# A change to a kernel

A Trainium2 kernel in raw Bass. Each change is traced through the code before it is run; then its result is given, and at the end why.

## The inputs

From the reference program:

~~~python
D_MODEL = 2048
BATCH = 1
SEQ = 512
DEPTH = 1
D_PLE = 256
RMS_EPS = 1e-6
POOL_WINDOWS = (2, 4, 8, 16)
N_POOL_GROUPS = 4
POOL_GROUP_DIM = 128
D_POOL = N_POOL_GROUPS * POOL_GROUP_DIM
N_HEADS = 12
QK_NOPE_DIM = 128
QK_ROPE_DIM = 64
QK_HEAD_DIM = QK_NOPE_DIM + QK_ROPE_DIM
V_HEAD_DIM = 128
Q_LORA_RANK = 512
KV_LORA_RANK = 512
D_ATTN = N_HEADS * V_HEAD_DIM
ROPE_THETA = 10000.0
Q_BLOCK = 128
D_MIX = D_POOL + D_ATTN
D_IN = D_POOL + Q_LORA_RANK + KV_LORA_RANK + QK_ROPE_DIM
PEER_HEADS = 8
PEER_N_KEYS = 128
PEER_N_EXPERTS = PEER_N_KEYS * PEER_N_KEYS
PEER_TOPK = 16
PEER_HALF_DIM = 128
PEER_QUERY_DIM = 2 * PEER_HALF_DIM
PEER_TOKEN_CHUNK = 128
PEER_V_SCALE = 0.5
kernel_name = "hymba_pool_mla_peer_block"
_drawn_inputs = setup_inputs
def setup_inputs(seed: int = 0) -> dict:
    key = jax.random.key(seed)
    ks = jax.random.split(key, 24)
    f32 = jnp.float32
    nrm = lambda k, shape, sc: jax.random.normal(k, shape, f32) * sc
    gain = lambda k, shape: 1.0 + 0.02 * jax.random.normal(k, shape, f32)
    L = DEPTH
    return {
        "x": jax.random.normal(ks[0], (BATCH, SEQ, D_MODEL), f32),
        "p": jax.random.normal(ks[1], (DEPTH, BATCH, SEQ, D_PLE), f32),
        "positions": jnp.broadcast_to(jnp.arange(SEQ, dtype=jnp.int32), (BATCH, SEQ)),
        "mix_norm_g": gain(ks[2], (L, D_MODEL)),
        "w_in": nrm(ks[3], (L, D_MODEL, D_IN), D_MODEL ** -0.5),
        "pool_w": nrm(ks[4], (L, N_POOL_GROUPS, POOL_GROUP_DIM, POOL_GROUP_DIM), POOL_GROUP_DIM ** -0.5),
        "pool_scale": gain(ks[5], (L, D_POOL)),
        "q_norm_g": gain(ks[6], (L, Q_LORA_RANK)),
        "w_uq": nrm(ks[7], (L, Q_LORA_RANK, N_HEADS * QK_HEAD_DIM), Q_LORA_RANK ** -0.5),
        "kv_norm_g": gain(ks[8], (L, KV_LORA_RANK)),
        "w_ukv": nrm(ks[9], (L, KV_LORA_RANK, N_HEADS * (QK_NOPE_DIM + V_HEAD_DIM)), KV_LORA_RANK ** -0.5),
        "w_o": nrm(ks[10], (L, D_MIX, D_MODEL), D_MIX ** -0.5),
        "ffn_norm_g": gain(ks[11], (L, D_MODEL)),
        "peer_wq": nrm(ks[12], (L, D_MODEL, PEER_HEADS * PEER_QUERY_DIM), D_MODEL ** -0.5),
        "peer_sub_keys": nrm(ks[13], (L, PEER_HEADS, 2, PEER_N_KEYS, PEER_HALF_DIM), PEER_HALF_DIM ** -0.5),
        "peer_u": nrm(ks[14], (L, PEER_N_EXPERTS, D_MODEL), D_MODEL ** -0.5),
        "peer_v": nrm(ks[15], (L, PEER_N_EXPERTS, D_MODEL), PEER_V_SCALE),
        "ple_norm_g": gain(ks[16], (L, D_MODEL)),
        "ple_w_gate": nrm(ks[17], (L, D_MODEL, D_MODEL), D_MODEL ** -0.5),
        "ple_w_proj": nrm(ks[18], (L, D_PLE, D_MODEL), D_PLE ** -0.5),
        "final_norm_g": gain(ks[19], (D_MODEL,)),
    }
def setup_inputs(seed=0):
    import zlib
    import numpy as np
    out = dict(_drawn_inputs(seed))
    spreads = {}
    factors = {'pool_scale': 18.488,
     'q_norm_g': 5.738,
     'kv_norm_g': 4.477,
     'ple_norm_g': 64.0,
     'final_norm_g': 8.472,
     'ffn_norm_g': 5.907}
    for name, (base, spread) in spreads.items():
        noise = np.random.default_rng([zlib.crc32(name.encode()), seed]).standard_normal(out[name].shape)
        drawn = base * np.exp(spread * noise) if base else spread * noise
        out[name] = __import__('jax').numpy.asarray(drawn.astype(out[name].dtype))
    for name, factor in factors.items():
        out[name] = (out[name] * factor).astype(out[name].dtype)
    return out
~~~

## The kernel

This version passes the check below. Parts that the changes do not touch are left out, as marked.

~~~python
from contextlib import ExitStack
import concourse.bass as bass
import numpy as np
from concourse import mybir
F32 = mybir.dt.float32
F32R = mybir.dt.float32r
BF16 = mybir.dt.bfloat16
U32 = mybir.dt.uint32
I32 = mybir.dt.int32
ALU = mybir.AluOpType
ACT = mybir.ActivationFunctionType
AX = mybir.AxisListType
P = 128
T = 512
D = 2048
DC = D // P
TC = T // P
# ... lines 18 to 23 left out
PH = 8
TOPK = 16
# ... lines 26 to 32 left out
TK = 42
# ... lines 34 to 52 left out
U_PEER = U_WQ + 2 * PH + N_GROUPS
PER_GROUP = 7
N_PEER = PER_GROUP * N_GROUPS
U_PROJ = U_PEER + N_PEER
U_AHEAD = U_PEER + 1 + PER_GROUP
N_AHEAD = U_PROJ - U_AHEAD
U_GATE = U_PROJ + 2
# ... lines 60 to 79 left out
def build_block(nc, x_t, p_t, positions, gains, consts, rope_cols, pool_inv, w_in, pool_w, w_head, w_v,
                w_o, w_q, keys, u_t, u_rows, v_t, v, w_proj, w_gate, out_t):
    ctx = ExitStack()
    with ctx:
# ... lines 84 to 86 left out
        def at(name, offset, shape, dtype=F32):
            return nc.alloc_sbuf_tensor_at(name, shape, dtype, offset=base + offset)
        K = 1024
# ... lines 90 to 93 left out
        h_at, one, two, rest = 40 * K, 72 * K, 136 * K, 200 * K
# ... lines 95 to 127 left out
        fold = at("fold", rest + 2 * K + 736, [P, TK])
# ... lines 129 to 135 left out
        sq_x = at("sq_x", two, [P, DC, T])
        x_acc = [at(f"x_acc{i}", two + (32 + 2 * i) * K, [P, T]) for i in range(4)]
        pos_i = at("pos_i", two + 54 * K, [P, T], I32)
        ang = at("ang", two + 50 * K, [P, T])
        turn = at("turn", two + 52 * K, [P, T])
        mask_f = at("mask_f", two + 44 * K, [P, P])
        l_hi = [at(f"l_hi{i}", two + 16 * K * i, [P, LC, T], F32R) for i in range(2)]
        l_lo = [at(f"l_lo{i}", two + 16 * K * i + 8 * K, [P, LC, T], F32R) for i in range(2)]
        sq_l = at("sq_l", two + 32 * K, [P, LC, T])
        rinv_l = at("rinv_l", two + 42 * K, [P, T])
        q_n = at("q_n", two + 32 * K, [P, T])
        q_r = at("q_r", two + 34 * K, [P, T])
        k_n = at("k_n", two + 36 * K, [P, T])
        v_h = [at(f"v_h{i}", two + (38 + 2 * i) * K, [P, TC, P]) for i in range(2)]
        prob_t = at("prob_t", two + 42 * K, [P, TC, T])
        prob = at("prob", two + 50 * K, [P, TC * (TC + 1) // 2, P])
        key_p = at("key_p", two + 55 * K, [P, T])
        key_r = at("key_r", two + 57 * K, [P, T])
        pool_wt = at("pool_wt", two + 59 * K, [P, 4, P])
        dup = at("dup", two + 61 * K, [P, P])
        k_all = at("k_all", one, [P, 2 * PH, NK])
        q_f = [at(f"q_f{i}", one + (8 + 2 * i) * K, [P, T]) for i in range(2)]
        s_f = [at(f"s_f{i}", one + (12 + 2 * i) * K, [P, TC, NK]) for i in range(2)]
        s_cut = at("s_cut", one + 16 * K, [P, TC, NK])
        carrier = at("carrier", one + 54 * K, [P, 1])
        cand = at("cand", one + 18 * K, [P, TC, PAIRS_ALL])
# ... lines 162 to 168 stand in the diff
        sel = [at(f"sel{i}", one + (42 + 2 * i) * K, [P, TC, PH, TOPK]) for i in range(3)]
        pair_e = at("pair_e", one + 59 * K, [P, 2, TOPK])
        cell = at("cell", rest + 18 * K + 832, [P, PH, TOPK], U32)
        put_gate = at("put_gate", rest + 19 * K + 320, [P, PH, TOPK])
        t_v = [at(f"t_v{i}", one + 48 * K + 256 * i, [P, TC, TOPK]) for i in range(2)]
        t_i = [at(f"t_i{i}", one + 49 * K + 256 * i, [P, TC, TOPK], U32) for i in range(2)]
        b_v = at("b_v", one + 50 * K, [P, TC, TOPK])
        b_pos = at("b_pos", one + 50 * K + 256, [P, TC, TOPK], U32)
        pos_hl = at("pos_hl", one + 51 * K, [P, 2, TC * TOPK], U32)
        b_exp = at("b_exp", one + 52 * K, [P, TC, TOPK])
        b_sum = at("b_sum", one + 52 * K + 256, [P, TC])
        b_inv = at("b_inv", one + 52 * K + 320, [P, TC])
        t_if = [at(f"t_if{i}", one + 53 * K + 256 * i, [P, TC, TOPK], BF16) for i in range(2)]
        hk_ij = at("hk_ij", one, [P, N_OH, 2 * OH, RUN], BF16)
        hk_g = at("hk_g", one + 3584, [P, N_OH, 3 * OH, RUN], BF16)
        hk_gate = at("hk_gate", one + 8960, [P, N_OH * OH])
        one_ij = [at(f"one_ij{i}", one + 9856 + 4 * K * i, [P, 2 * OH, NK // RUN, RUN], BF16) for i in range(2)]
        one_g = [at(f"one_g{i}", one + 9856 + 8 * K + 6 * K * i, [P, 3 * OH, NK // RUN, RUN], BF16) for i in range(2)]
        iota_b = at("iota_b", one + 9856 + 20 * K, [P, NK // RUN, RUN], BF16)
        g_blk = [at(f"g_blk{i}", one + (30 + 16 * i) * K, [P, NK, TB]) for i in range(2)]
        h_out = at("h_out", one + 62 * K, [P, TW])
        H = TW * 4
        row_at_one = 10 * H
        beside = [at(f"beside{i}", two + 32 * K * i, [P, DC, T]) for i in range(2)]
        a_hi = [at(f"a_hi{i}", one + H * i, [P, TW], F32R) for i in range(5)]
        a_lo = [at(f"a_lo{i}", one + (H * (5 + i) if i < 4 else row_at_one + 16 * K), [P, TW], F32R) for i in range(5)]
# ... lines 195 to 286 left out
        oh_ij = sem("oh_ij")
        g_done = sem("g_done")
        g_out = sem("g_out")
        g_first = sem("g_first")
        g_copied = sem("g_copied")
        g_stored = [sem(f"g_stored{i}") for i in range(2)]
        g_in = [sem(f"g_in{i}") for i in range(2)]
        e_scaled, e_gelu, e_gated, e_hi, e_ready = (
            sem(f"e_{n}") for n in ("scaled", "gelu", "gated", "hi", "ready"))
        v_done = sem("v_done")
        v_added = sem("v_added")
        fold_made, expert_b_in = sem("fold_made"), sem("expert_b_in")
        b_cleared = sem("b_cleared")
        stage_ready, stage_used = sem("stage_ready"), sem("stage_used")
        stage_b_ready, stage_b_used = sem("stage_b_ready"), sem("stage_b_used")
        rows_out, col_made = sem("rows_out"), sem("col_made")
        row_in = [sem(f"row_in{i}") for i in range(4)]
        top_row_in = sem("top_row_in")
        row_done = sem("row_done")
        dots_gelu, mix_ready = sem("dots_gelu"), sem("mix_ready")
        acc_turned, acc_added = sem("acc_turned"), sem("acc_added")
        p_in = sem("p_in")
        p_hi, p_ready = sem("p_hi"), sem("p_ready")
        x3_hi_ready, x3_ready, h3_sq = (sem(f"x3_{n}") for n in ("hi", "ready", "sq"))
        proj_done, act_proj_out, dve_proj_out = sem("proj_done"), sem("act_proj_out"), sem("dve_proj_out")
        gate_pre, gate_sig, gate_mul, h_end = (sem(f"gate_{n}") for n in ("pre", "sig", "mul", "end"))
        end_sq = sem("end_sq")
# ... lines 314 to 320 stand in the diff
            return m if m or not par else GROUP
        def head_block(j):
            return j if j < HEAD_HALF else j - HEAD_HALF + 8
        def chunk(tensor, n):
            if isinstance(n, int):
                return tensor[:, n, :]
            return tensor[:, bass.ds(n, 1), :].rearrange("p a t -> p (a t)")
        def row_slot(k):
            return (k - TOP) % 2 if k < FRONT else (k - FRONT) % 4
        def row_loads(k):
            if k < FRONT:
                return (k - TOP) // 2 + 1
            return (k - FRONT) // 4 + 1 + (EARLY // 2 if row_slot(k) < 2 else 0)
        def group_rows(g):
            if g < 2:
                return (3, 11)[g]
            if g < G_DOT:
                return 10 if g == 8 else 11
            return 10 if g % 3 == 1 else 11
        def row_positions(g):
            skipped = {3: (0, 1, 2, 3, 4, 5, 7, 9, 11), 10: (9, 11), 11: (11,), 12: ()}[group_rows(g)]
            return tuple(p for p in range(12) if p not in skipped)
        def b_places(g):
            if g < 2:
                return ((), (8, 9, 10))[g]
            if g >= G_DOT and group_rows(g) == 10:
                return 5, 8
# ... lines 348 to 397 left out
        def _(sp):
# ... lines 399 to 492 left out
            def peer_group(g, par, first=False, last=False):
# ... lines 494 to 496 left out
                if not first and not last:
# ... lines 498 to 500 left out
                for q in range(4):
                    load_peer(g, 3 + q - (1 if last else 0), par, v_t, g * 4 + q, first=first)
                    if last and q == 1:
# ... lines 504 to 515 left out
            peer_group(N_GROUPS - 1, 1, last=True)
            for n in range(2):
                load_unit(U_PROJ + n, packed(w_proj, n))
# ... lines 519 to 526 left out
        def _(pe):
            def passes(out, blk, slot, m_hi, m_lo, first, last):
                pe.matmul(out, w_hi[slot][:, blk, :], m_hi, start=first, stop=False)
                pe.matmul(out, w_hi[slot][:, blk, :], m_lo, start=False, stop=False)
                return pe.matmul(out, w_lo[slot][:, blk, :], m_hi, start=False, stop=last)
# ... lines 532 to 604 left out
            def turn_probs(hd, t):
# ... lines 606 to 608 left out
                elif t >= 2:
# ... lines 610 to 753 left out
            pe.wait_ge(topk_step, PER_TOPK * PH)
# ... lines 755 to 794 left out
            def fold_acc_b():
                for half in range(2):
                    pe.wait_ge(acc_added, 3 + half)
                    for c in range(DC // 2):
                        k = DC // 2 * half + c
                        mm = pe.matmul(bank[6 + half][:, c * TK:(c + 1) * TK], row_acc_b[:, k * P:(k + 1) * P],
                                       fold[:, :], start=True, stop=True)
# ... lines 802 to 808 left out
            def late_product(g, par, u, slot):
                half_in(u, 0)
                half_in(u, 1)
                for i, m in enumerate((0, 3, 1, 2)):
                    if i == 0:
                        pe.wait_ge(e_ready, GROUP * g + GROUP - 1)
                    elif i == 3:
# ... lines 816 to 823 left out
            def free_bank(g, q, c, keeping, first):
# ... lines 825 to 827 left out
                elif not first:
# ... lines 829 to 831 left out
            def second_product(g, par, q, u, slot, first=False, keeping=True, ends=False):
# ... lines 833 to 836 left out
                for c in range(4):
# ... lines 838 to 840 left out
                    elif not holds:
# ... lines 842 to 848 left out
            def peer_group(g, par, first=False, last=False, ends=False):
                keeping = not last
                for k, scaled in enumerate((g * GROUP, g * GROUP + 1, g * GROUP + 3)[:2 if last else 3]):
# ... lines 852 to 856 left out
                    if last:
# ... lines 858 to 862 left out
                for q in range(4):
                    k = 3 + q - (1 if last else 0)
                    u, slot = peer_unit(g, k), place(peer_unit(g, k), peer_slot(k, par))
                    if last and q == 0:
# ... lines 867 to 879 left out
            peer_group(N_GROUPS - 1, 1, last=True)
            pe.wait_ge(p_ready, 2)
            for n in range(DC):
                u, b = U_PROJ + n // 8, n % 8 * 2
# ... lines 884 to 887 left out
                elif 2 <= n < 6:
# ... lines 889 to 923 left out
        def _(act):
            def hi(u, slot, halves=(0, 1), n=8, ahead=0):
                slot = place(u, slot)
                for s in halves:
                    act.wait_ge(raw_loaded[s], 16 * u + (16 - 16 * ahead))
                    if s == 0 and not (isinstance(u, int) and u < 2):
                        act.wait_ge(weights_used, u - 1)
                    act.activation(w_hi[slot][:, 8 * s:8 * s + n, :], raw[s][:, 0:n, :], ACT.Copy)\
                       .then_inc(hi_ready, 1)
            def hi_peer(g, k, par, halves=(0, 1), first=False):
                u, slot = peer_unit(g, k), peer_slot(k, par)
                if first:
                    return hi(u, slot, halves)
# ... lines 937 to 951 left out
            for i in range(4):
                if i < 2:
                    hi(0, 0, halves=(i,))
                for c in range(4 * i, 4 * i + 4):
                    if c == 0:
                        act.wait_ge(x_first, 16)
                    elif c == 1 or c % 4 == 0:
# ... lines 959 to 961 left out
            hi(1, 1)
            for c in range(DC):
                if c == 8:
                    hi(2, 0)
                act.activation(sq_x[:, c, :], h[:, c, :], ACT.Square).then_inc(sq_ready, 1)
            hi(3, 1)
            hi(4, 0)
            std(0, rinv)
            hi(5, 1)
# ... lines 971 to 979 left out
            hi(6, 0)
# ... lines 981 to 983 left out
            with act.Fori(0, 2) as i:
                hi(2 * i + 7, 1)
                hi(2 * i + 8, 0)
            latent_sq(1)
            hi(11, 1)
            std(2, rinv_l)
            latent_hi(1)
            hi(12, 0)
            act.wait_ge(key_sum, 1)
            act.activation(key_r[:, :], bank[6][:, :], ACT.Copy).then_inc(key_ready, 1)
            hi(U_HEAD0, U_HEAD0 % 2, n=HEAD_HALF)
# ... lines 995 to 1016 left out
            def head(hd, slot, n=HEAD_HALF):
                u = hd + U_HEAD
                hi(u + 1, 1 - slot, n=n)
# ... lines 1020 to 1025 left out
            hi(U_V, U_V % 2)
            head_q(0)
            head_k(U_HEAD0)
            for n in range(1, N_V):
                hi(U_V + n, (U_V + n) % 2)
# ... lines 1031 to 1034 left out
            hi(U_HEAD + 1, (U_HEAD + 1) % 2, n=HEAD_HALF)
# ... lines 1036 to 1043 left out
            def residual_out(n, k):
                hi(n + U_WO + 1, (U_WO + 1 + k) % 2)
# ... lines 1046 to 1074 left out
            hi(U_WQ + 1, (U_WQ + 1) % 2)
            std(3, rinv)
            hi(U_WQ + 2, U_WQ % 2)
# ... lines 1078 to 1089 left out
            def choice(i, turning=False):
                u = 4 * i + U_WQ - 2
                hi(u + 1, (U_WQ + 1) % 2)
# ... lines 1093 to 1097 left out
                hi(u + 2, U_WQ % 2)
# ... lines 1099 to 1104 left out
                hi(u + 3, (U_WQ + 1) % 2)
                score_out(2 * i, 0)
                hi(u + 4, U_WQ % 2)
# ... lines 1108 to 1116 left out
            for e in range(PLAIN):
                if e != PLAIN - 2:
                    hi(U_ALONE + e + 1, (U_ALONE + e + 1) % 2)
# ... lines 1120 to 1129 left out
                if e == 5:
# ... lines 1131 to 1139 left out
                    act.wait_ge(topk_step, PER_TOPK * PH)
                    hi(U_ALONE + PLAIN - 1, (U_ALONE + PLAIN - 1) % 2, halves=(0,))
                    act.wait_ge(b_cleared, 2)
                    for q in range(SHARE):
                        if q == 2:
                            hi(U_ALONE + PLAIN - 1, (U_ALONE + PLAIN - 1) % 2, halves=(1,))
# ... lines 1146 to 1170 left out
            def hi_half(e, half):
                hi(U_ALONE + e, (U_ALONE + e) % 2, halves=(half,))
# ... lines 1173 to 1189 left out
                        spill_alone(PLAIN + i)
            act.wait_ge(expert_b_in, 16 * 2 * SHARE)
            rows_stage_b(0)
            for q in range(N_OH):
                gate_set(q)
            act.wait_ge(g_out, 2 * N_OH)
            act.wait_ge(weights_used, U_PEER + 1)
            for b in range(ONE_TB - 2, ONE_TB):
                act.activation(g_tile[0][:, b + PUT_TB, :, :], g_blk[b % 2][:, 0:GROUP, :], ACT.Copy).then_inc(g_copied, 1)
            def rows_evict_b(i):
                act.wait_ge(stage_b_used, i + 1)
                if i == 0:
                    act.wait_ge(g_stored[0], 16 * ((ONE_TB + 1) // 2))
                    act.wait_ge(g_stored[1], 16 * (ONE_TB // 2))
                act.activation(x_rows_b[:, 4 * P * i:4 * P * (i + 1)], bank[6 + i % 2][:, :], ACT.Copy).then_inc(rows_out, 1)
            def gelu(j):
                act.wait_ge(e_scaled, j + 1)
                act.activation(h_g[:, :, :], by_blocks(h_s), ACT.Gelu_apprx_tanh).then_inc(e_gelu, 1)
            def gated_hi(j, a):
                act.wait_ge(e_gated, j + 1)
                act.activation(by_blocks(a_hi[a]), h_a[:, :, :], ACT.Copy).then_inc(e_hi, 1)
            def activate(j, a):
                gelu(j)
                gated_hi(j, a)
            def third_hi(c):
                act.wait_ge(v_added, adds_before(N_GROUPS - 1) + c + 1)
# ... lines 1216 to 1221 stand in the diff
            def peer_group(g, par, first=False, last=False):
                p = g * GROUP + 1
                def between(k, j, a):
                    hi_peer(g, k, par, halves=(0,), first=first)
                    gelu(j)
                    hi_peer(g, k, par, halves=(1,), first=first)
                    gated_hi(j, a)
                if first:
                    act.wait_ge(row_done, FRONT)
                    hi_peer(g, 1, par, first=True)
                    act.wait_ge(g_stored[1], 16 * (ONE_TB // 2))
                    rows_stage_b(1)
                    act.wait_ge(g_done, 2 * N_OH)
                    gelu(0)
                    gated_hi(0, a_slot(0, par))
                    gelu(p)
                    hi_peer(g, 2, par, halves=(0,), first=True)
                    gated_hi(p, a_slot(3, par))
                    hi_peer(g, 2, par, halves=(1,), first=True)
                    activate(p + 1, a_slot(1, par))
                else:
                    between(1, p, a_slot(3, par))
                    between(2, p + 1, a_slot(1, par))
                if last:
                    activate(p + 2, a_slot(2, par))
                else:
                    between(3, p + 2, a_slot(2, par))
                    if first:
                        rows_evict_b(0)
                        rows_evict_b(1)
                        rows_stage_b(2)
                        rows_stage_b(3)
                    between(4, p + 3, a_slot(0, 1 - par))
                    if first:
                        rows_evict_b(2)
# ... lines 1257 to 1262 stand in the diff
                    elif q and not (first and q == 3):
                        hi_peer(g, 4 + q, par, first=first)
                    elif q:
                        hi_peer(1, 0, 1)
                    if last and q == 1:
# ... lines 1268 to 1278 stand in the diff
                peer_group(2 * g2, 0)
                peer_group(2 * g2 + 1, 1)
            peer_group(G_DOT - 1, 0)
            act.wait_ge(row_done, ALL_ROWS)
            act.activation(mix[:, :], dots[:, :], ACT.Gelu_apprx_tanh, scale=rinv_col[:, 0:1]).then_inc(dots_gelu, 1)
            act.activation(mix_b[:, :], dots_b[:, :], ACT.Gelu_apprx_tanh, scale=rinv_col[:, 2:3]).then_inc(dots_gelu, 1)
            peer_group(G_DOT, 1)
            with act.Fori(G_DOT // 2 + 1, N_GROUPS // 2 - 1) as g2:
                peer_group(2 * g2, 0)
# ... lines 1288 to 1298 stand in the diff
                if more:
                    hi(n + U_GATE + 1, (U_GATE + 1 + k) % 2, ahead=N_AHEAD)
                act.wait_ge(gate_pre, n + 1)
                act.activation(g_sig[:, :], g_pre[:, :], ACT.Sigmoid).then_inc(gate_sig, 1)
                if not more:
                    return
                alone()
                act.wait_ge(h_end, n + 1)
                act.activation(bank[2 + k][:, :], chunk(h, n), ACT.Square).then_inc(end_sq, 1)
            act.wait_ge(gate_pre, 1)
            act.activation(g_sig[:, :], g_pre[:, :], ACT.Sigmoid).then_inc(gate_sig, 1)
            act.wait_ge(h_end, 1)
            act.activation(bank[2][:, :], h[:, 0, :], ACT.Square).then_inc(end_sq, 1)
            with act.Fori(0, (DC - 2) // 2) as i:
                gate_out(2 * i + 1, 1)
                gate_out(2 * i + 2, 0)
            gate_out(DC - 1, 1, more=False)
            act.wait_ge(col_var, 1)
            act.activation(row_sum[:, :], row_sum[:, :], ACT.Sqrt).then_inc(col_std, 1)
        @block.vector
        def _(dve):
            def lo(u, slot, halves=(0, 1), n=8):
                slot = place(u, slot)
                for s in halves:
                    dve.wait_ge(hi_ready, 2 * u + s + 1)
                    dve.tensor_tensor(w_lo[slot][:, 8 * s:8 * s + n, :], raw[s][:, 0:n, :],
                                      w_hi[slot][:, 8 * s:8 * s + n, :].bitcast(F32), ALU.subtract)\
                       .then_inc(lo_ready, 1)
# ... lines 1327 to 1336 left out
            def inverse(k, buf, n):
                dve.wait_ge(stat_sum, k + 1)
                dve.tensor_scalar(buf[:, :], bank[7][:, :], 1.0 / n, EPS, ALU.mult, ALU.add).then_inc(stat_var, 1)
# ... lines 1340 to 1354 left out
            dve.tensor_reduce(fold[:, :], ident[:, 0:SHARE * TK].rearrange("p (q t) -> p t q", t=TK), AX.X, ALU.add)\
# ... lines 1356 to 1358 left out
            def add_squares(i):
                dve.wait_ge(sq_ready, 4 * i + 4)
                dve.tensor_reduce(x_acc[i][:, :], sq_x[:, 4 * i:4 * i + 4, :].rearrange("p c t -> p t c"), AX.X, ALU.add)\
# ... lines 1362 to 1371 left out
            for i in range(1, 4):
                dve.wait_ge(x_added, 3 + i)
                dve.tensor_tensor(x_acc[0][:, :], x_acc[0][:, :], x_acc[i][:, :], ALU.add).then_inc(x_added, 1)
# ... lines 1375 to 1392 left out
            rope_do(dve.tensor_scalar(turn[:, :], ang[:, :], 1 / two_pi, magic, ALU.mult, ALU.add))
            rope_do(dve.tensor_scalar(turn[:, :], turn[:, :], -magic, None, ALU.add))
            for c in (c1, c2, c3):
                rope_do(dve.scalar_tensor_tensor(ang[:, :], turn[:, :], -c, ang[:, :], ALU.mult, ALU.add))
            rope_do(dve.tensor_scalar(ang[:, :], ang[:, :], rope_c[:, 1:2], None, ALU.add))
            rope_do(dve.tensor_scalar(turn[:, :], ang[:, :], float(np.float32(np.pi)), -two_pi, ALU.is_gt, ALU.mult))
            rope_do(dve.tensor_tensor(ang[:, :], ang[:, :], turn[:, :], ALU.add))
# ... lines 1400 to 1492 left out
            def acc_add(a, n, b, squares):
                dve.wait_ge(squares, n + 1)
                dve.wait_ge(acc_step, ACC * a + n + 1)
                dve.tensor_tensor(acc[:, :], acc[:, :], bank[b][:, :], ALU.add).then_inc(acc_step, 1)
            acc_clear()
            dve.wait_ge(x_again, 64)
            with dve.Fori(0, DC // 2) as i:
                for k in range(2):
# ... lines 1501 to 1503 left out
                    dve.tensor_tensor(chunk(h, n), bank[k][:, :], chunk(h, n), ALU.add).then_inc(h_ready, 1)
# ... lines 1505 to 1513 left out
            def step_by_step(done):
                k = [0]
                def step(ins, max_next=False):
                    k[0] += 1
                    ins.then_inc(topk_step, 1)
                    if max_next:
                        before_max(topk_step, done + k[0])
                    else:
                        dve.wait_ge(topk_step, done + k[0])
                return step, k
# ... lines 1524 to 1527 left out
            def top16(step, values, index, src, cut, n, mid=lambda: None, late=lambda: None):
                for t in range(TC):
                    ins = dve.max(values[:, t, 0:8], src[:, t, 0:n])
                step(ins, max_next=True)
# ... lines 1532 to 1534 left out
                step(ins, max_next=True)
# ... lines 1536 to 1538 left out
                step(ins, max_next=True)
# ... lines 1540 to 1542 left out
                step(ins)
            def half_topk(step, n, p, late=lambda: None):
                before_max(s_ready, n + 1)
                top16(step, t_v[p], t_i[p], s_f[p], s_cut, NK, late=late)
                step(dve.tensor_copy(t_if[p][:, :, :], t_i[p][:, :, :]))
            def best_pairs(step, **more):
                runs = [P, TC, FULL, TOPK]
                dve.tensor_tensor(cand[:, :, FULL * TOPK:PAIRS_ALL], t_v[0][:, :, FULL:TOPK],
                                  t_v[1][:, :, 0:1].to_broadcast([P, TC, TOPK - FULL]), ALU.add)
                step(dve.tensor_tensor(cand[:, :, 0:FULL * TOPK].rearrange("p t (a b) -> p t a b", b=TOPK),
                                       t_v[0][:, :, 0:FULL].unsqueeze(3).to_broadcast(runs),
                                       t_v[1][:, :, :].unsqueeze(2).to_broadcast(runs), ALU.add),
                     max_next=True)
                top16(step, b_v, b_pos, cand, cand_cut, PAIRS_ALL, **more)
            def keys_and_gates(step, hd, between=lambda: None):
                dve.tensor_tensor(b_exp[:, :, :], b_v[:, :, :], b_v[:, :, 0:1].to_broadcast([P, TC, TOPK]),
                                  ALU.subtract).then_inc(gate_in, 1)
                flat = b_pos[:, :, :].rearrange("p t k -> p (t k)")
                dve.tensor_scalar(pos_hl[:, 0, :], flat, 4, None, ALU.logical_shift_right)
                step(dve.tensor_scalar(pos_hl[:, 1, :], flat, 15, None, ALU.bitwise_and))
                step(dve.scalar_tensor_tensor(low_over[:, :], flat, float(FULL * TOPK), pos_hl[:, 1, :], ALU.is_ge, ALU.mult))
                def in_runs(tile):
                    return tile.unsqueeze(2).to_broadcast([P, TC * TOPK, RUN])
                dve.tensor_tensor(pos_b[:, 0, :, :], in_runs(pos_hl[:, 0, :]), in_runs(low_over[:, :]), ALU.add)
                step(dve.tensor_tensor(pos_b[:, 1, :, :], in_runs(pos_hl[:, 1, :]), in_runs(low_over[:, :]), ALU.subtract))
                runs = [P, TC * TOPK, TOPK // RUN, RUN]
                for p in range(2):
                    dve.tensor_tensor(pick[p][:, :, :].rearrange("p k (a r) -> p k a r", r=RUN),
                                      pos_b[:, p, :, :].unsqueeze(2).to_broadcast(runs),
                                      ranks[:, None, :].to_broadcast([P, TC * TOPK, TOPK])
                                      .rearrange("p k (a r) -> p k a r", r=RUN), ALU.is_equal)\
                       .then_inc(pick_ready, 1)
                dve.wait_ge(pick_ready, 2 * hd + 2)
                for p in range(2):
                    ins = dve.tensor_tensor(
                        picked[p][:, :, :].rearrange("p (t k) m -> p t k m", t=TC),
# ... lines 1579 to 1584 stand in the diff
                def chosen(i):
                    if isinstance(hd, int):
                        return sel[i][:, :, hd, :]
                    return sel[i][:, :, bass.ds(hd, 1), :].rearrange("p t a k -> p t (a k)")
                def of_head(tensor):
                    if isinstance(hd, int):
                        return tensor[:, hd, :]
# ... lines 1592 to 1598 stand in the diff
                                       ALU.mult))
                i_of, j_of = chosen(0), chosen(1)
                dve.scalar_tensor_tensor(of_head(expert), i_of[:, TCD, :], float(NK), j_of[:, TCD, :], ALU.mult, ALU.add)
                dve.scalar_tensor_tensor(of_head(expert_c), i_of[:, TCD - 1, :], float(NK), j_of[:, TCD - 1, :],
                                         ALU.mult, ALU.add)
                dve.scalar_tensor_tensor(pair_e[:, 0, :], j_of[:, 0, :], float(NK * TB),
                                         rope_c[:, 2:3].to_broadcast([P, TOPK]), ALU.mult, ALU.add)
                step(dve.tensor_scalar(pair_e[:, 1, :], i_of[:, 0, :], float(TB), None, ALU.mult))
                step(dve.tensor_tensor(of_head(cell), pair_e[:, 0, :], pair_e[:, 1, :], ALU.add))
            lo(U_WQ + 1, (U_WQ + 1) % 2)
            inverse(3, rinv, D)
            dve.tensor_copy(ranks[:, :], iota[:, 0:TOPK]).then_inc(consts_done, 1)
            dve.wait_ge(consts_done, 5)
            query_out(0, 0, U_WQ)
            lo(U_WQ + 2, U_WQ % 2)
            query_out(1, 1, U_WQ + 1)
            def lo_half(u, slot, half):
                return lambda: lo(u, slot, halves=(half,))
            even, odd = U_WQ % 2, (U_WQ + 1) % 2
            lo(U_WQ + 3, odd)
            def column(tensor, k):
                return tensor[:, k:k + 1] if isinstance(k, int) else tensor[:, bass.ds(k, 1)]
            def top_dot(k):
                if isinstance(k, int) and k == 0:
                    dve.wait_ge(rows_out, 4)
                dve.wait_ge(top_row_in, 16 * k + 16)
                dve.scalar_tensor_tensor(top_row[:, :], top_row[:, :], 1.0, x_rows[:, :], ALU.mult, ALU.mult,
                                         accum_out=column(dots, k)).then_inc(row_done, 1)
            def choose_head(i):
                u = 4 * i + U_WQ - 2
                step, k = step_by_step(PER_TOPK * (i - 1))
                half_topk(step, 2 * i - 2, 0, late=lo_half(u + 2, even, 0))
                lo(u + 2, even, halves=(1,))
                query_out(2 * i, 0, u)
                half_topk(step, 2 * i - 1, 1)
                lo(u + 3, odd)
                best_pairs(step, mid=lo_half(u + 4, even, 0), late=lo_half(u + 4, even, 1))
# ... lines 1636 to 1638 left out
                keys_and_gates(step, i - 1, between=lo_half(u + 5, odd, 0))
                lo(u + 5, odd, halves=(1,))
                assert k[0] == PER_TOPK
# ... lines 1642 to 1645 left out
            step, k = step_by_step(PER_TOPK * (PH - 1))
            half_topk(step, 2 * PH - 2, 0, late=lo_half(U_ALONE + 2, even, 0))
            lo(U_ALONE + 2, even, halves=(1,))
            half_topk(step, 2 * PH - 1, 1)
            lo(U_ALONE + 3, odd)
            best_pairs(step, mid=lo_half(U_ALONE + 4, even, 0), late=lo_half(U_ALONE + 4, even, 1))
            top_dot(TOP - 1)
            keys_and_gates(step, PH - 1, between=lo_half(U_ALONE + 5, odd, 0))
            assert k[0] == PER_TOPK
# ... lines 1655 to 1662 left out
            def row_mix(k, b, loads, before, part_b=False):
# ... lines 1664 to 1670 left out
                dve.scalar_tensor_tensor(to[:, :], row[b][:, :], column(mix_b if part_b else mix, k), to[:, :],
                                         ALU.mult, ALU.add).then_inc(row_done, 1)
# ... lines 1673 to 1689 left out
            def one_hots(q, s):
# ... lines 1691 to 1697 left out
                for part in range(3):
                    ins = dve.tensor_tensor(one_g[s][:, OH * part:OH * (part + 1), :, :], one_ij[s][:, 0:OH, :, :],
# ... lines 1700 to 1742 left out
            def add_acc(i):
                dve.wait_ge(acc_turned, i + 1)
                hc = h[:, 4 * i:4 * i + 4, T - P:T]
                dve.tensor_tensor(hc, bank[6 + i % 2][:, :].rearrange("p (c k) -> p c k", k=P), hc, ALU.add)\
                   .then_inc(acc_added, 1)
            def add_acc_b():
                for half in range(2):
                    dve.wait_ge(acc_turned, 5 + half)
                    hc = h[:, DC // 2 * half:DC // 2 * (half + 1), TD:TD + TK]
                    dve.tensor_tensor(hc, bank[6 + half][:, 0:DC // 2 * TK].rearrange("p (c k) -> p c k", k=TK), hc, ALU.add)\
                       .then_inc(acc_added, 1)
            def peer_group(g, g2, par, first=False, last=False, rows=lambda position: None):
                ends = g == KEPT_GROUPS - 1
                p = g * GROUP + 1
                def lo_half(k, s):
                    if last and k == 6:
                        lo(U_PROJ, U_PROJ % 2, halves=(s,))
                    elif first and k == 7:
# ... lines 1761 to 1792 left out
                if last:
# ... lines 1794 to 1801 left out
                if last:
                    add_acc(2)
                    add_acc(3)
                keeping = not last
                def add_v(q, c):
# ... lines 1807 to 1810 left out
                    else:
                        dve.wait_ge(weights_used, peer_unit(g, 3 + q - (1 if last else 0)) + 1)
                    hc = h[:, 4 * q + c, 0:TD]
                    out = bank[KEPT[q] if keeping and kept(q, c) else 2 + c]
                    dve.tensor_tensor(hc, out[:, 0:TD], hc, ALU.add).then_inc(v_added, 1)
                for q in range(4):
                    k = 4 + q - (1 if last else 0)
                    chained = q == 0 and not last
                    if chained:
                        scale(p + 3, 0, 1 - par, g2 + par, peer_unit(g, 2), (3 + par) % 2)
                        rows(5)
                    else:
                        rows((5, 6, 8, 10)[q])
                    if last and q == 1:
                        add_acc_b()
                    if last and q == 2:
                        pt_low()
                    lo_half(k, 0)
                    add_v(q, 0)
                    if chained:
                        gate(p + 3, 0, 1 - par, g2 + par)
                    lo_half(k, 1)
                    add_v(q, 1)
                    if chained:
                        if first:
                            dve.wait_ge(g_first, 16)
                            dve.wait_ge(g_stored[0], 16 * ((ONE_TB + 1) // 2))
                        gated_lo(p + 3, 0, 1 - par)
                    elif q == 2:
                        rows(9)
                    elif q == 1:
                        rows(7)
                    elif q == 3:
                        rows(11)
                    add_v(q, 2)
                    add_v(q, 3)
# ... lines 1847 to 1852 stand in the diff
                    dve.tensor_tensor(pt_lo[:, c, :], pt[:, c, :], pt_hi[:, c, :].bitcast(F32), ALU.subtract)\
                       .then_inc(p_ready, 1)
            def third_lo(c):
                dve.wait_ge(x3_hi_ready, c + 1)
# ... lines 1857 to 1862 stand in the diff
            def in_group(g, op_a, op_b):
                def row_at(position):
                    if position not in row_positions(g):
                        return
                    n = row_positions(g).index(position)
                    if n in a_places(g):
                        op_a(a_places(g).index(n))
                    else:
                        op_b(b_places(g).index(n))
                return row_at
            def dots_of(g):
                def dot_a(s):
                    n = first_place(g) + a_places(g)[s]
                    row_dot(first_a(g) + s, row_slot(n), row_loads(n))
                def dot_b(s):
                    n = first_place(g) + b_places(g)[s]
                    if g == 1 and s == 0:
                        dve.wait_ge(rows_out, 8)
                    row_dot(first_b(g) + s, row_slot(n), row_loads(n), part_b=True)
                return in_group(g, dot_a, dot_b)
            def mixes_of(g):
                def mix_a(s):
                    n = first_place(g) + a_places(g)[s]
                    if g == G_DOT and s == 0:
                        dve.wait_ge(dots_gelu, 2)
                        dve.tensor_tensor(mix_b[:, :], mix_b[:, :], gate_rows_b[:, :], ALU.mult)
                        dve.tensor_tensor(mix[:, :], mix[:, :], gate_rows[:, :], ALU.mult).then_inc(mix_ready, 1)
                        dve.wait_ge(mix_ready, 1)
                    row_mix(first_a(g) + s, row_slot(n), row_loads(n), before=n)
                def mix_b_(s):
                    n = first_place(g) + b_places(g)[s]
                    row_mix(first_b(g) + s, row_slot(n), row_loads(n), before=n, part_b=True)
                return in_group(g, mix_a, mix_b_)
            peer_group(0, 0, 0, first=True, rows=dots_of(0))
            for g in range(1, G_DOT):
                peer_group(g, g // 2, g % 2, rows=dots_of(g))
            for g in range(G_DOT, N_GROUPS - 1):
                peer_group(g, g // 2, g % 2, rows=mixes_of(g))
            acc_clear()
            peer_group(N_GROUPS - 1, N_GROUPS // 2 - 1, 1, last=True)
            def proj_out(n):
                if n % 8 == 7:
                    dve.wait_ge(weights_used, U_PROJ + n // 8 + 1)
                else:
                    dve.wait_ge(proj_done, n + 1 - n // 8)
# ... lines 1908 to 1921 stand in the diff
            def gate_out(n, k, more=True):
                if more:
                    lo(n + U_GATE + 1, (U_GATE + 1 + k) % 2)
                dve.wait_ge(weights_used, n + U_GATE + 1)
                dve.tensor_tensor(g_pre[:, :], bank[k][:, :], rinv[:, :], ALU.mult).then_inc(gate_pre, 1)
                dve.wait_ge(gate_sig, n + 1)
                dve.tensor_tensor(g_mul[:, :], g_sig[:, :], chunk(proj, n), ALU.mult).then_inc(gate_mul, 1)
                dve.wait_ge(gate_mul, n + 1)
                dve.tensor_tensor(chunk(h, n), chunk(h, n), g_mul[:, :], ALU.add).then_inc(h_end, 1)
                if not isinstance(n, int) or n < DC - 1:
                    acc_add(2, n, 2 + k, end_sq)
            gate_out(0, 0, more=False)
            with dve.Fori(0, (DC - 2) // 2) as i:
                gate_out(2 * i + 1, 1)
                gate_out(2 * i + 2, 0)
            dve.wait_ge(stat_sum, 6)
            dve.tensor_scalar(neg_max[:, :], bank[6][:, 0:2 * TC:2], 1.0 / D, EPS, ALU.mult, ALU.add)
            gate_out(DC - 1, 1, more=False)
            dve.wait_ge(h_end, DC)
            dve.tensor_tensor(sq_h[0][:, :], h[:, DC - 1, :], h[:, DC - 1, :], ALU.mult).then_inc(end_sq, 1)
            dve.wait_ge(stat_sum, 7)
            dve.scalar_tensor_tensor(row_sum[:, :], bank[7][:, 0:2 * TC:2], 1.0 / D, neg_max[:, :], ALU.mult, ALU.add)\
               .then_inc(col_var, 1)
            dve.wait_ge(col_std, 1)
            dve.reciprocal(row_inv[:, :], row_sum[:, :]).then_inc(col_inv, 1)
            dve.wait_ge(col_inv, 1)
# ... lines 1948 to 1955 left out
        def _(pool):
# ... lines 1957 to 1962 left out
            for g, w in enumerate(WINDOWS):
# ... lines 1964 to 1967 left out
                for e in range(g + 1):
                    s = 2 ** e
                    win_do(pool.tensor_tensor(win[i][:, s:T], src[:, s:T], src[:, 0:T - s], ALU.add))
# ... lines 1971 to 1985 left out
            def put_gate_of(hd, k):
                if k == 0:
                    pool.wait_ge(topk_step, PER_TOPK * (hd + 1))
                    if hd:
                        pool.wait_ge(gates_put, 16 * TOPK * hd)
                pool.indirect_dma_start(g_dram.rearrange("b j i t -> (b j i t)").unsqueeze(1),
                                        bass.IndirectOffsetOnAxis(ap=cell[:, hd, k:k + 1], axis=0),
                                        put_gate[:, hd, k:k + 1], None, compute_op=ALU.add)\
                    .then_inc(gates_put, 16)
            def load_row(n, index=None, table=None):
# ... lines 1996 to 1999 left out
                elif n < FRONT + 4:
# ... lines 2001 to 2113 left out
~~~

## The check

Each version is built for the chip and then run in the instruction-level simulator with its race detector on. The run must end, and the outputs must be finite and agree with the reference within bounds. A version can fail by a data race, a semaphore race, a deadlock, NaN or inf, wrong values, a read of memory that it has not written, or a refusal by the build. The simulator fills memory that was never written with NaN and refuses most reads of bytes that still belong to an earlier tile. The race detector takes semaphore waits and drains, with what follows from them, as order. Queue order serves between TensorE's matmuls and transposes, except in the row-tile case below; on another engine it does not order a compute instruction's write after an earlier compute instruction's read, whatever the distance. It also counts as data races, when nothing orders them, two engines on one PSUM bank and 32-partition quadrant, reads included; two matmuls from different row tiles of one tiling mode into one bank and quadrant; and two Pool instructions in which different Q7 cores both read or both write the same 16 partitions, the cores being counted from each operand's start partition. A wait on an engine's compute instruction covers its earlier compute instructions. Most reads of SBUF or PSUM bytes last written under another tensor's name are refused, padding included.

## Change 1, to the kernel above

~~~diff
--- before.py
+++ after.py
@@ -162,7 +162,8 @@
         cand_cut = at("cand_cut", one + 18 * K + 2304, [P, TC, PAIRS_ALL])
         low_over = at("low_over", one + 51 * K + 512, [P, TC * TOPK], U32)
         pick = [at(f"pick{i}", one + (23 + 2 * i) * K, [P, TC * TOPK, TOPK], BF16) for i in range(2)]
-        picked = [at(f"picked{i}", one + (27 + 2 * i) * K, [P, TC * TOPK, TOPK], BF16) for i in range(2)]
+        picked_both = at("picked_both", one + 27 * K, [P, 2 * TC * TOPK, TOPK], BF16)
+        picked = [picked_both[:, TC * TOPK * i:TC * TOPK * (i + 1), :] for i in range(2)]
         pos_b = at("pos_b", one + 31 * K, [P, 2, TC * TOPK, RUN], BF16)
         ranks = at("ranks", one + 32 * K, [P, TOPK], BF16)
         top_row = at("top_row", one + 33 * K, [P, D])
@@ -314,7 +315,7 @@
         col_var, col_std, col_inv, diag_ready = (sem(n) for n in ("col_var", "col_std", "col_inv", "diag_ready"))
         fin_ready = sem("fin_ready")
         out_stored = sem("out_stored")
-        PER_TOPK = 24
+        PER_TOPK = 25
         ROPE_STEPS = 11
         ACC = DC + 1
         def a_slot(m, par):
@@ -1216,6 +1217,7 @@
                 act.wait_ge(acc_added, 6)
                 act.activation(x2_hi[:, c, :], h[:, c, :], ACT.Copy,
                                scale=gain[:, G_PLE - C_GAIN + c:G_PLE - C_GAIN + c + 1]).then_inc(x3_hi_ready, 1)
+            def third_sq(c):
                 if c >= 2:
                     act.wait_ge(acc_step, ACC + c)
                 act.activation(sq_h[c % 2][:, :], h[:, c, :], ACT.Square).then_inc(h3_sq, 1)
@@ -1257,6 +1259,8 @@
                         rows_evict_b(3)
                 for q in range(4):
                     if last and q == 3:
+                        for c in range(4, 8):
+                            third_hi(c)
                         hi(U_PROJ, U_PROJ % 2, ahead=N_AHEAD)
                     elif last:
                         hi_peer(g, 3 + q, par)
@@ -1268,11 +1272,10 @@
                         act.wait_ge(p_in, 16)
                         for c in range(2):
                             act.activation(pt_hi[:, c, :], pt[:, c, :], ACT.Copy).then_inc(p_hi, 1)
-                    if last and q:
-                        for c in range(2 * q - 2, 2 * q if q < 3 else DC):
+                    if last and 0 < q < 3:
+                        for c in range(2 * q - 2, 2 * q):
                             third_hi(c)
-                            if c == 9:
-                                hi(U_PROJ + 1, (U_PROJ + 1) % 2, ahead=N_AHEAD)
+                            third_sq(c)
             peer_group(0, 0, first=True)
             peer_group(1, 1)
             with act.Fori(1, G_DOT // 2) as g2:
@@ -1288,11 +1291,22 @@
                 peer_group(2 * g2 + 1, 1)
             peer_group(N_GROUPS - 2, 0)
             peer_group(N_GROUPS - 1, 1, last=True)
+            third_hi(8)
+            third_hi(9)
+            hi(U_PROJ + 1, (U_PROJ + 1) % 2, ahead=N_AHEAD)
             for n in range(0, DC, 2):
                 if n == 8:
                     hi(U_GATE, U_GATE % 2, ahead=N_AHEAD)
                 act.wait_ge(proj_done, n + 1 - n // 8)
                 act.activation(proj[:, n, :], bank[n % 8][:, :], ACT.Copy).then_inc(act_proj_out, 1)
+                if n < 6:
+                    third_hi(n + 10)
+                    third_hi(n + 11)
+                elif n >= 8:
+                    third_sq(n - 4)
+                    third_sq(n - 3)
+            for c in range(12, DC):
+                third_sq(c)
             hi(U_GATE + 1, (U_GATE + 1) % 2, ahead=N_AHEAD)
             std(4, rinv)
             def gate_out(n, k, more=True):
@@ -1579,6 +1593,11 @@
                         pick[p][:, :, :].rearrange("p (t k) m -> p t k m", t=TC),
                         t_if[p][:, :, :].unsqueeze(2).to_broadcast([P, TC, TOPK, TOPK]), ALU.mult)
                 step(ins)
+                def fold(n):
+                    return dve.tensor_tensor(picked_both[:, :, 0:n], picked_both[:, :, 0:n], picked_both[:, :, n:2 * n],
+                                             ALU.add)
+                step(fold(TOPK // 2))
+                fold(TOPK // 4)
                 dve.wait_ge(gate_exp, hd + 1)
                 step(dve.tensor_reduce(b_sum[:, :], b_exp[:, :, :], AX.X, ALU.add))
                 step(dve.reciprocal(b_inv[:, :], b_sum[:, :]))
@@ -1592,7 +1611,7 @@
                     return tensor[:, bass.ds(hd, 1), :].rearrange("p a k -> p (a k)")
                 between()
                 for p in range(2):
-                    dve.tensor_reduce(chosen(p), picked[p][:, :, :].rearrange("p (t k) m -> p t k m", t=TC),
+                    dve.tensor_reduce(chosen(p), picked[p][:, :, 0:TOPK // 4].rearrange("p (t k) m -> p t k m", t=TC),
                                       AX.X, ALU.add)
                 dve.tensor_tensor(of_head(put_gate), b_exp[:, 0, :], b_inv[:, 0:1].to_broadcast([P, TOPK]), ALU.mult)
                 step(dve.tensor_tensor(chosen(2), b_exp[:, :, :], b_inv[:, :].unsqueeze(2).to_broadcast([P, TC, TOPK]),
@@ -1847,6 +1866,8 @@
                     if last and q:
                         for c in range(2 * q - 2, 2 * q):
                             third_lo(c)
+                            if c < 4:
+                                third_sum(c)
             def pt_low():
                 for c in range(2):
                     dve.wait_ge(p_hi, c + 1)
@@ -1857,6 +1878,7 @@
                 dve.scalar_tensor_tensor(x2_lo[:, c, :], h[:, c, :],
                                          gain[:, G_PLE - C_GAIN + c:G_PLE - C_GAIN + c + 1],
                                          x2_hi[:, c, :].bitcast(F32), ALU.mult, ALU.subtract).then_inc(x3_ready, 1)
+            def third_sum(c):
                 dve.wait_ge(h3_sq, c + 1)
                 dve.wait_ge(acc_step, ACC + c + 1)
                 dve.tensor_tensor(acc[:, :], acc[:, :], sq_h[c % 2][:, :], ALU.add).then_inc(acc_step, 1)
@@ -1908,14 +1930,18 @@
                 dve.tensor_copy(proj[:, n, :], bank[n % 8][:, :]).then_inc(dve_proj_out, 1)
             for c in range(6, DC):
                 third_lo(c)
+                if c == 9:
+                    lo(U_PROJ + 1, (U_PROJ + 1) % 2)
                 if c in (9, 11, 13):
                     proj_out(c - 8)
-                if c == 9:
-                    lo(U_PROJ + 1, (U_PROJ + 1) % 2)
             proj_out(7)
             lo(U_GATE, U_GATE % 2)
             for n in range(9, DC, 2):
                 proj_out(n)
+                third_sum(n - 5)
+                third_sum(n - 4)
+            for c in range(12, DC):
+                third_sum(c)
             lo(U_GATE + 1, (U_GATE + 1) % 2)
             inverse(4, rinv, D)
             acc_clear()
~~~

### Trace

1. The diff, hunk by hunk.
   - `picked_both` replaces two tensors at `one + 27 * K`; `picked[i]` become slices of it.
   - `PER_TOPK` goes from 24 to 25 (semaphore `topk_step`).
   - ACT `third_hi` is split: `x2_hi` and `x3_hi_ready` stay, `third_sq` takes `sq_h` and `h3_sq`.
   - ACT last group: chunks 0..3 keep both parts, and `third_hi(4..7)` goes before `hi(U_PROJ)`.
   - ACT tail: `third_hi(8..15)` and `third_sq(4..15)` move around the projection copies.
   - `keys_and_gates` gains two folds, and the final reduce reads 4 columns.
   - DVE `third_lo` is split, with `third_sum` taking `acc` and `acc_step`; the tail is reordered.

2. Space and names. `picked_both` is 2·64·16·2 = 4096 bytes, from 27K to 31K, where `pos_b` starts. That is exactly the former pair. Writes by the multiply and reads by folds and reduce all go through one tensor, so no foreign-name read arises. `picked[p][:, :, :]` slices a slice. The local `def fold(n)` hides the tensor `fold` only inside `keys_and_gates`, which does not use that tensor; PE's `fold[:, :]` and the DVE reduce into it keep the outer name.

3. Fold values. Does halving lose anything? `pick` is a 0/1 comparison with the 16 ranks, and `picked` multiplies it by an index of at most 127 in bf16. A row has at most one nonzero entry, so every bf16 sum is exact. `fold(8)` adds columns 8..15 onto 0..7; `fold(4)` adds 4..7 onto 0..3; the reduce reads 0..3 over both halves. An add into bf16 through `tensor_tensor` already occurs for `pos_b`. The output coincides with the first input element for element, and `tensor_tensor` has no two-port mode by the Trainium skill (VectorE), so the split-half overlap hazard does not arise. The shapes are [P, 128, 8] and [P, 128, 4].

4. Fold ordering. The Trainium skill states that the DRAIN that follows every VectorE op does not make a same-engine read-after-write safe, so waits or explicit drains are needed.
   - The multiplies are followed by `step(ins)`, whose wait covers both.
   - `step(fold(TOPK // 2))` waits before `fold(TOPK // 4)` reads columns 0..7.
   - `fold(TOPK // 4)` carries no increment, but the next `step(dve.tensor_reduce(b_sum...))` waits on a later DVE instruction, and that covers the fold.
   
   The `chosen(p)` reduces come after that step and the reciprocal's. Each head's end steps (`pair_e`, `cell`) cover its reduces before the next head writes `picked`.

5. Step count. Exactly one `step` is added, 24 + 1 = 25, and `assert k[0] == PER_TOPK` agrees. `step_by_step(PER_TOPK * (i - 1))` starts head 1 at 25, and the last head ends at 200. The waits `PER_TOPK * PH` and `PER_TOPK * (hd + 1)` scale with it, so the Pool's `cell` read still waits for the head's last step.

6. Accumulator arithmetic. ACC = 17. The `acc_clear` before the last group makes `acc_step` 18. `third_sum(c)` waits for 18 + c, which is the clear plus sums 0..c-1, and makes 19 + c. `third_sq(c)` waits for 17 + c, meaning sum c-2 is done, which frees `sq_h[c % 2]`. After c = 15 the value is 34. Both chains run in ascending c, so the `h3_sq` and `x3_hi_ready` counts match.

7. Last group.
   - ACT q=1 does `third_hi` and `third_sq` for 0 and 1; DVE q=1 ends with lo and sum for 0 and 1.
   - `third_hi` waits for `acc_added` 6, which DVE reaches by `add_acc_b()` early in its q=1.
   - ACT q=2 issues its weight conversion first, then `third_sq(2)` waits for 19, sum 0 from DVE q=1. DVE q=2 sums 2 and 3.
   - ACT q=3 now does `third_hi(4..7)` first. Chunk 7 needs the eighth `v_added` of this group, which is `add_v(1, 3)`.
   
   Could DVE be waiting for `hi(U_PROJ)` before that add? That wait is `lo_half(6, ...)` in DVE q=3, after all q=1 adds. No cycle.

8. Are these earlier copies safe? Chunk c of `h` takes its product add, and `acc_added` 6 covers all four `add_acc` calls and both halves of `add_acc_b`. The addition order into chunks 4..7 is complete before the read. The addresses of `x2_hi`, `sq_h` and `proj` are left out, so aliasing cannot be checked from printed lines; PE's reads of the a tiles last through q=3 either way, while `x2_hi` was already being written from q=1.

9. First half of the projection. ACT: `third_hi(8)`, `third_hi(9)`, `hi(U_PROJ+1)`, copy n=0, `third_hi(10, 11)`, copy n=2, 12 and 13, copy n=4, 14 and 15. DVE: `third_lo(6..9)`, `lo(U_PROJ+1)`, `proj_out(1)`, lo 10 and 11, `proj_out(3)`, lo 12 and 13, `proj_out(5)`, 14 and 15, `proj_out(7)`.
   
   `third_lo(10)` needs ACT's copy n=0, which needs `proj_done` 1: unit `U_PROJ` and `p_ready` 2, both finished in the last group. The conversion of `U_PROJ+1` waits for `weights_used` at `U_PROJ`, the end of the last group's products, not for any projection. All `v_added` increments precede this part. It advances.

10. Second half. At n=8 ACT converts `U_GATE`, waiting for `weights_used` at `U_PROJ+1`, meaning blocks 0..7; DVE's `proj_out(7)` waits for the same and then does `lo(U_GATE)`.
    - ACT n=8: `third_sq(4)` needs 21 and `third_sq(5)` needs 22; sum 3 already gave 22.
    - DVE n=9: sums 4 and 5, reaching 24.
    - ACT n=10: `third_sq(6)` needs 23 and `third_sq(7)` needs 24, both met.
    - ACT n=14 / DVE n=15: chunks 10 and 11, then 12..15 alternate to 34.
    
    Projection blocks 8..15 need bank evictions from the first eight, which precede every deferred sum. DVE's `proj_out(15)` waits for `weights_used` at `U_PROJ+2`. No mutual wait appears.

11. Does PE want the total sooner than it now comes? PE's statistic lines are left out. However, `inverse(4, rinv, D)` reads bank 7 after `proj_out(15)` has read bank 7 as the projection, in the old order too. The statistic therefore cannot be placed before block 15 in that bank, and a wait for 34 lies past the whole projection. The deferred sums need no later PE work.

12. The end. `third_sq(12..15)` precedes ACT's `hi(U_GATE+1)`; DVE's matching sums precede `lo(U_GATE+1)` and `inverse(4)`. The next `acc_clear` follows `inverse`, whose `stat_sum` wait covers PE's read of `acc`. ACT's late reads of `h` for the squares are covered by `h3_sq` waits before DVE's gate writes to `h`. The order of hi and lo units is still `U_PROJ`, `U_PROJ+1`, `U_GATE`, `U_GATE+1`, so `hi_ready` and `lo_ready` counts hold. `third_sum` is defined before the first call of DVE's `peer_group`.

13. Weighing. No fault was found. The riskiest new access is the in-place `fold(TOPK // 4)`: its input is closed by `step(fold(TOPK // 2))`, its output by the wait in `step(dve.tensor_reduce(b_sum...))`. The deferred squares are closed by the `acc_step` waits. The residue is the omitted addresses and PE lines. The forecast is a pass.

Verdict before the run: it passes the check (chance of passing: 86 in 100).

### Result

The version passed the check. It also gave the right result on a Trainium2 chip.

## Why change 1 passed

A near version read memory that it had not written, or went out of bounds:

~~~text
RuntimeError: Attempt to read data for sbuf tensor picked_both_134 (id: 91) accessed memory that's potentially conflicting with
  - picked0_132 (line 88, 
~~~

From that version to this one:

~~~diff
--- before.py
+++ after.py
@@ -163,6 +163,6 @@
         low_over = at("low_over", one + 51 * K + 512, [P, TC * TOPK], U32)
         pick = [at(f"pick{i}", one + (23 + 2 * i) * K, [P, TC * TOPK, TOPK], BF16) for i in range(2)]
-        picked = [at(f"picked{i}", one + (27 + 2 * i) * K, [P, TC * TOPK, TOPK], BF16) for i in range(2)]
         picked_both = at("picked_both", one + 27 * K, [P, 2 * TC * TOPK, TOPK], BF16)
+        picked = [picked_both[:, TC * TOPK * i:TC * TOPK * (i + 1), :] for i in range(2)]
         pos_b = at("pos_b", one + 31 * K, [P, 2, TC * TOPK, RUN], BF16)
         ranks = at("ranks", one + 32 * K, [P, TOPK], BF16)
~~~

The place that could most easily have broken is the name under which the selected indices are read. The new fold reads `picked_both[:, :, 0:n]` and `picked_both[:, :, n:2 * n]` over both halves at once, while the multiplies write through `picked[p]`. The line that keeps this right is `picked = [picked_both[:, TC * TOPK * i:TC * TOPK * (i + 1), :] for i in range(2)]`: the two halves are slices of the one tensor, so multiply, folds and the final reduce all carry the name `picked_both`.

The near version kept `picked` as two tensors of its own, at `one + 27 * K` and 2K further, and laid `picked_both` over the same bytes. Its message says a read of `picked_both_134` met memory conflicting with `picked0_132`: bytes last written under another name. The rule is the check's, confirmed by the message. The bytes were the same ones, so the near version's fault is one of naming; no run of it on a chip is shown.

The rest holds by waits. `step(ins)` stands before the first fold, `step(fold(TOPK // 2))` before the second, and the wait after the `b_sum` reduce covers the second fold before `chosen(p)` is formed. One added step matches `PER_TOPK = 25`. The moved sums keep their `acc_step` and `h3_sq` waits.

The trace in hindsight. The forecast was right. Step 2 decided it: writes and reads all go through `picked_both`, which is exactly what the near version lacked. Steps 3 to 5 close the in-place folds, their waits and the count of 25 per head; 8 heads give 200. The `acc_step` figures recount correctly: 18 after the clear, 22 after sum 3, 34 after sum 15. Steps 8 and 11 rested partly on left-out lines: the addresses of `x2_hi`, `sq_h` and `proj`, and where PE forms the statistic. The pass settles those doubts for the check, and the chip run gave the right result.

To carry over. When two adjacent buffers are joined so that one instruction can cover both, check that every writer and reader uses the joined tensor or slices of it, since this check refuses most reads of bytes last written under another tensor's name.
